# A change to a kernel

A Trainium2 kernel in raw Bass. Each change is traced through the code before it is run; then its result is given, and at the end why.

## The inputs

From the reference program:

~~~python
D_MODEL = 1024
BATCH = 1
SEQ = 256
DEPTH = 2
N_MIXERS = 2
N_CONV_LAYERS = (DEPTH + 1) // 2
N_ATTN_LAYERS = DEPTH // 2
N_HEADS = 16
HEAD_DIM = D_MODEL // N_HEADS
MOBA_BLOCK = 256
MOBA_TOP_K = 3
Q_CHUNK = 64
CONV_WIDTH = 31
D_FF = 4 * D_MODEL
N_MOD = 6
EPS = 1e-6
GRID_W = 64
CTX_LEN = 256
CHUNK = 128
A_WIDTH = 2 * D_MODEL
A_GROUPS = 8
A_GW = A_WIDTH // A_GROUPS
HEAD_DIM_2 = 64
N_HEADS_2 = D_MODEL // HEAD_DIM_2
N_KV_HEADS = N_HEADS_2 // 4
GQA_GROUP = N_HEADS_2 // N_KV_HEADS
B_WIDTH = N_HEADS_2 * HEAD_DIM_2
KV_WIDTH = N_KV_HEADS * HEAD_DIM_2
WINDOW = 128
ATT_BLOCK = 128
BAND = ATT_BLOCK + 2 * WINDOW
ROPE_AXIS_DIM = HEAD_DIM_2 // 2
ROPE_BASE = 10000.0
LN_EPS = 1e-5
NEG_INF = -1e30
_drawn_inputs = setup_inputs
def setup_inputs(seed=0):
    out = dict(first_inputs(seed))
    for name, value in second_inputs(seed + 1).items():
        if name != "x":
            out[name + "_2"] = value
    return out
def setup_inputs(seed=0):
    import zlib
    import numpy as np
    out = dict(_drawn_inputs(seed))
    spreads = {}
    factors = {'conv_b_in': 8.0,
     'conv_dw_b': 7.645,
     'conv_ln_b': 8.0,
     'conv_b_out': 8.0,
     'attn_q_norm_g': 8.0,
     'attn_k_norm_g': 6.382,
     'ctx_2': 8.0,
     'c_ctx_2': 4.108,
     'ada_b_2': 8.0,
     'ln_b_2': 4.027,
     'a_ln_g_2': 8.0,
     'a_ln_b_2': 8.0,
     'a_b_s_2': 8.0,
     'b_w_in_2': 2.703,
     'b_sink_2': 64.0,
     'b_w_out_2': 2.768}
    for name, (base, spread) in spreads.items():
        noise = np.random.default_rng([zlib.crc32(name.encode()), seed]).standard_normal(out[name].shape)
        drawn = base * np.exp(spread * noise) if base else spread * noise
        out[name] = __import__('jax').numpy.asarray(drawn.astype(out[name].dtype))
    for name, factor in factors.items():
        out[name] = (out[name] * factor).astype(out[name].dtype)
    return out
~~~

## The kernel

This version passes the check below. Parts that the changes do not touch are left out, as marked.

~~~python
import math
from contextlib import ExitStack
import numpy as np
import concourse.bass as bass
from concourse import mybir
P = 128
D = 1024
KT = D // P
T = 256
UC = 256
UNIT = KT * UC
RING = 4
SPLITS = 2
PAIRS = 3
HEADS = 16
DH = D // HEADS
# ... lines 17 to 24 left out
EPS = 1e-6
# ... lines 26 to 36 left out
UNITS = []
for j in range(4):
    UNITS += [("conv_a", j), ("conv_g", j)]
CONV_OUT = len(UNITS)
UNITS += [("conv_out", j) for j in range(4)]
MLP0 = len(UNITS)
UNITS += mlp_units(0)
QKV = len(UNITS)
# ... lines 45 to 47 left out
MLP1 = len(UNITS)
# ... lines 49 to 57 left out
MIX_B = len(UNITS)
# ... lines 59 to 62 left out
NW = len(UNITS)
VECTORS = [(block, layer, part) for block, parts in ((1, 6), (2, 3)) for layer in range(2)
           for part in range(parts)]
VEC = {v: i for i, v in enumerate(VECTORS)}
MOD_BEFORE = [0] * NW
# ... lines 68 to 74 stand in the diff
    46, 47, 48, 49, 50, 51, 52, 53,
    55, 56, 62, 64,
    66, 68, 71, 73, 76, 78, 81, 83,
    94, 95, 96, 97,
# ... lines 79 to 136 left out
XU_A = XU_MLP1 + 32
XU_B = XU_A + 32
SET = [KT * i for i in range(12)]
FIRST_OF_SET = {0: 0, CONV_OUT: 1, MLP0: 2, QKV: 3, WO: 4, MLP1: 5, MIX_A: 7, MIX_B: 8, B_OUT: 10}
# ... lines 141 to 155 stand in the diff
for _name, _k in (
    ("ada_b", 96), ("ada_b_2", 48), ("mix_g", 16), ("mlp_g", 16),
    ("conv_b_in", 16), ("conv_dw", STEPS * SHIFTS * KT), ("conv_dw_b", 8), ("conv_ln_g", 8), ("conv_ln_b", 8),
    ("conv_b_out", 8), ("qn_g", 1), ("kn_g", 1), ("ln_g_2", 16), ("ln_b_2", 16), ("a_ln_g", 16),
# ... lines 160 to 174 left out
    return sum(1 for u in UNITS[:w] if u[0] == "w1")
def head_of(k, off):
    return 4 * (2 * (k // 4) + off) + k % 4
def build(nc, stream, cols_in, cond_in, const_in, x_in, ctx_in, ws_in, bs_in, out):
    with ExitStack() as ctx:
        def sb(name, shape, dt=F32):
            return ctx.enter_context(nc.sbuf_tensor(name, shape, dt))
        def sem(name):
            return ctx.enter_context(nc.semaphore(name))
# ... lines 184 to 190 left out
        V = sb("V", [P, 8192])
        HT = sb("HT", [P, KT * T])
# ... lines 193 to 204 left out
        neg_sink = sb("neg_sink", [P, HEADS])
        gain3 = sb("gain3", [P, 2, KT])
        shift3 = sb("shift3", [P, 2, KT])
        mod1 = sb("mod1", [P, 12, KT])
        mod2 = sb("mod2", [P, 6, 2, KT])
        gate_b = sb("gate_b", [P, KT])
        rows = sb("rows", [P, 3, T])
        bst = sb("bst", [P, 4, 4, 6])
# ... lines 213 to 218 stand in the diff
        XH, XL = X_both[:, 0], X_both[:, 1]
        FH, FL = F_both[:, 0], F_both[:, 1]
        def stat_rows(n):
# ... lines 222 to 227 stand in the diff
        slopes = con[0:HEADS, CONST["slopes"]:CONST["slopes"] + 1]
        block_mask = con[:, CONST["block"]:CONST["block"] + CHANS]
        perm = con[:, CONST["perm"]:CONST["perm"] + P]
        alibi = SM[:, 1, 0:3 * P]
# ... lines 232 to 234 left out
        rq = rows[0:HEADS, 0, :]
# ... lines 236 to 238 left out
        def cl(name, i=0, n=1):
            return col[:, COLS[name] + i:COLS[name] + i + n]
        U = V[:, 0:KT * (T + PAD)].rearrange("p (k t) -> p k t", k=KT)
        CV = V[:, 2304:2304 + 2048].rearrange("p (k t) -> p k t", k=KT)
        TS = V[:, 4352:4352 + 2048].rearrange("p (k t) -> p k t", k=KT)
# ... lines 244 to 253 left out
        ROPED = [(Q[:, 2 * j:2 * j + 2, :], Q_hi[:, 2 * j:2 * j + 2, :], Q_lo[:, 2 * j:2 * j + 2, :])
# ... lines 255 to 258 left out
        H = HT[:, :].rearrange("p (k t) -> p k t", k=KT)
# ... lines 260 to 295 left out
        dot_done = sem("dot_done")
        mod_step = sem("mod_step")
        sq_ready = sem("sq_ready")
# ... lines 299 to 304 stand in the diff
        h_scaled = sem("h_scaled")
        h_final = sem("h_final")
        acts_hi = sem("acts_hi")
        acts_lo = sem("acts_lo")
        x_updated = sem("x_updated")
        drained = {"act": sem("drained_act"), "dve": sem("drained_dve"), "x": x_updated,
                   "value": sem("drained_values"),
                   "sum": sem("blocks_summed")}
# ... lines 313 to 315 left out
        diag_ready = sem("diag_ready")
        u_shifted = [sem(f"u_shifted{b}") for b in range(2)]
        conv_summed = sem("conv_summed")
# ... lines 319 to 325 stand in the diff
        f_sq = sem("f_sq")
        f_lo = sem("f_lo")
        q_sum = sem("q_sum")
# ... lines 329 to 374 left out
        roped_hi = sem("roped_hi")
        roped_lo = sem("roped_lo")
        block = ctx.enter_context(nc.Block())
# ... lines 378 to 384 stand in the diff
                c = UNIT * AHEAD[w]
                return [m[:, c:c + UNIT].rearrange("p (k c) -> p k c", k=KT) for m in (FH, FL)]
            return w_hi[:, w % SPLITS], w_lo[:, w % SPLITS]
# ... lines 388 to 395 left out
        def tiles(w, n):
            return pair(w).rearrange("p (i t) -> p i t", i=2)[:, :, 0:n]
        A_OUT_2 = UNITS.index(("a_out", 1, 0))
        @block.sync
        def _(sp):
# ... lines 401 to 403 left out
            for n in range(NS):
# ... lines 405 to 407 left out
                if n in SHIFT_AT:
                    j = SHIFT_AT.index(n)
                    sp.wait_ge(drained["dve"], DRAINED[2 * j + 1][1])
                    if j >= 2:
                        sp.wait_ge(conv_summed, j - 1)
# ... lines 413 to 440 left out
            for k in range(0, KT, 2):
                sp.wait_ge(h_final, k + 2)
                sp.dma_start(out[:, k:k + 2, :], H[:, k:k + 2, :]).then_inc(out_stored, 16)
            sp.wait_ge(out_stored, 16 * (KT // 2))
        @block.scalar
        def _(act):
            A = nc.scalar.activation
            def split_hi(w):
                n = WHERE[w]
                act.wait_ge(slot_loaded[n % RING], 16 * (n // RING + 1))
                if w >= SPLITS:
                    act.wait_ge(unit_done, w - 4 if w in AHEAD else w - SPLITS + 1)
                A(halves(w)[0].rearrange("p k c -> p (k c)"), raw[:, n % RING, :],
                  ACT.Copy).then_inc(weight_hi, 1)
            def squares(n, src, dst, ready, tiles_=range(KT)):
                for k in tiles_:
                    ready(k)
                    A(dst[:, k, :], src[:, k, :], ACT.Square).then_inc(sq_ready, 1)
            def rstd(n):
# ... lines 460 to 469 stand in the diff
                    act.wait_ge(h_scaled, first + k + 1)
                    A(XH[:, k, c:c + T], src[:, k, :], ACT.Identity, bias=bias(k))\
                        .then_inc(acts_hi, 1)
            def modulated_hi(m, src, c, which):
                for k in which:
                    A(XH[:, k, c:c + T], src[:, k, :], ACT.Identity, bias=mod2[:, 0, m, k:k + 1],
                      scale=mod2[:, 1, m, k:k + 1]).then_inc(acts_hi, 1)
            def shift_copies(j):
                act.wait_ge(drained["dve"], DRAINED[2 * j + 1][1])
                if j >= 2:
                    act.wait_ge(conv_summed, j - 1)
# ... lines 481 to 485 left out
            def conv_copy(j):
                act.wait_ge(conv_summed, j + 1)
                for i in range(2):
                    A(CV[:, 2 * j + i, :], conv_bank(j)[:, i, :], ACT.Identity,
                      bias=cl("conv_dw_b", 2 * j + i)).then_inc(conv_copied, 1)
            def copy_block(w):
# ... lines 492 to 499 left out
                elif UNITS[w - 2][0] == "w2" and u[0] in ("w1", "w2"):
                    act.wait_ge(x_updated, X_DONE[w - 2])
                A(dst, tiles(w, 2 * T)[:, :, T:2 * T], ACT.Copy).then_inc(block_copied, 1)
# ... lines 503 to 512 left out
            def drain(w):
# ... lines 514 to 519 left out
                elif w in JOINED:
                    act.wait_ge(drained["sum"], DRAINED[w][1])
                elif w in LAST:
                    act.wait_ge(half_done, LAST.index(w) + 1)
# ... lines 524 to 526 left out
                if kind == "conv_g":
                    j = u[1]
                    for i in range(2):
                        if j >= 1:
                            act.wait_ge(drained["dve"], DRAINED[w - 2][1])
                        A(EV[:, j % 2, i * T:(i + 1) * T], tiles(w, T)[:, i, :], ACT.Sigmoid,
                          bias=cl("conv_b_in", 8 + 2 * j + i)).then_inc(gate_sigmoid, 1)
                elif kind == "conv_out":
# ... lines 535 to 538 left out
                    for i in range(2):
# ... lines 540 to 544 left out
                        ins = A(e[:, i * T:(i + 1) * T], tiles(w, T)[:, i, :], ACT.Identity,
                                bias=gate_b[:, k:k + 1], scale=mod1[:, 2, k:k + 1])
# ... lines 547 to 612 left out
                if kind in ("k", "v"):
                    if w == QKV + 4:
                        act.wait_ge(q_prep, 2)
                        A(rq, rq, ACT.Sqrt).then_inc(q_rstd, 1)
                    if kind == "v" and u[1] == 0:
                        act.wait_ge(k_prep, 2)
                        A(rk, rk, ACT.Sqrt).then_inc(k_rstd, 1)
                    if kind == "v" and u[1] == 2:
                        nc.scalar.preload_act_table(ACT.Exp)
            def attention_1(a, b):
                for p in range(a, b):
                    if 5 <= p < KT + 5:
                        k = p - 5
                        act.wait_ge(alibi_out, k + 1)
                        A(XH[:, k, 0:T], misc[:, k % 2, 0:T], ACT.Copy).then_inc(acts_hi, 1)
                    if p < KT:
                        b = p % 3
                        for off in range(2):
                            for t, (a, c) in enumerate(((0, P), (P, 3 * P))):
                                i = 2 * off + t
                                act.wait_ge(alibi_max, 4 * p + i + 1)
                                A(S1[off][:, b, a:c], S1[off][:, b, a:c], ACT.Exp,
                                  bias=sm[:, b, i:i + 1], scale=-1.0,
                                  accum_out=sm[:, b, 4 + i:5 + i]).then_inc(alibi_exp, 1)
                    if 2 <= p < KT + 2:
                        h = p - 2
                        act.wait_ge(alibi_turned, 2 * h + 1)
                        A(PT1[0][:, h % 2, :], prod[:, 1, 0:3 * P], ACT.Copy).then_inc(alibi_copied_act, 1)
                    if p == KT + 2:
                        split_hi(WO + 1)
            def roped_tiles_hi(a, b):
                for n in range(a, b):
                    src, hi, _ = ROPED[n]
                    act.wait_ge(roped, 3 * (n + 1))
                    A(hi, src, ACT.Copy).then_inc(roped_hi, 1)
            def attention_2(a, b):
                for p in range(a, b):
                    if p == 2:
                        roped_tiles_hi(4, 5)
                    if p >= 6 and p % 2 == 0:
                        k = (p - 6) // 2
                        act.wait_ge(o_gated, k + 1)
                        A(XH[:, k, 0:T], H[:, k, :], ACT.Copy).then_inc(acts_hi, 1)
# ... lines 656 to 670 left out
            def boundary(n):
                if n in (MLP0, QKV, MLP1):
                    i, s, shift = {MLP0: (2, 2, 3), QKV: (3, 3, 6), MLP1: (4, 5, 9)}[n]
                    rstd(i)
                    act.wait_ge(unit_done, n)
                    biased_hi(i, s, lambda k: mod1[:, shift, k:k + 1])
# ... lines 677 to 694 stand in the diff
                    act.wait_ge(row_sums, 1)
                    act.wait_ge(f_lo, 32)
                    A(RSB, misc[:, :, :].rearrange("p a (b c) -> p (a b) c", c=P), ACT.Copy)\
                        .then_inc(row_copied, 1)
                    act.wait_ge(acts_lo, SET[8])
                    A(X[:, :, :], X[:, :, :], ACT.Copy, scale=ALPHA).then_inc(x_scaled, 1)
                elif n == MIX_B:
                    squares(5, X, H, lambda k: act.wait_ge(centred, 8 + k + 1))
# ... lines 703 to 707 left out
            A(cond_t[:, 0, :], cond[:, 0, :], ACT.Sigmoid).then_inc(cond_sigmoid, 1)
            act.wait_ge(params_loaded, 32)
            A(beta_x[:, :], cl("ln_b_2", 0, 8), ACT.Copy, scale=ALPHA).then_inc(beta_ready, 1)
# ... lines 711 to 714 left out
            for s in range(NW + 2):
# ... lines 716 to 743 left out
                if s == COND_2_UNIT - 3:
                    act.wait_ge(cond_loaded, 32)
                    A(cond_t, cond_2, ACT.Sigmoid).then_inc(cond_sigmoid, 1)
                if s == MIX_B + 2:
                    squares(6, C, H2, lambda k: act.wait_ge(centred, 16 + k + 1))
# ... lines 749 to 803 left out
        def _(dve):
            vec = nc.vector
            stt, ts, tt = vec.scalar_tensor_tensor, vec.tensor_scalar, vec.tensor_tensor
            count = {"x": 0, "mod": 0, "dots": 0}
            def split_lo(w):
                n = WHERE[w]
                hi, lo = halves(w)
                dve.wait_ge(weight_hi, w if w in AHEAD else w + 2 if w + 1 in AHEAD else w + 1)
                ins = tt(lo.rearrange("p k c -> p (k c)"), raw[:, n % RING, :],
                         hi.rearrange("p k c -> p (k c)").bitcast(F32), ALU.subtract)
                if w in AHEAD:
                    assert WHERE[w] == WHERE[w - 1] + 1
                    ins.then_inc(ahead_split, 1)
                    dve.wait_ge(ahead_split, sorted(AHEAD).index(w) + 1)
                else:
                    ins.then_inc(unit_consumed, 2 if w + 1 in AHEAD else 1)
# ... lines 820 to 823 left out
            def dots(n, pieces=(0, 1)):
# ... lines 825 to 827 left out
                got = dot[:, vi % 2]
                if quarter == 0 and vi >= 2 and 0 in pieces:
                    dve.wait_ge(mod_step, MOD_DONE[vi - 2])
                for i in pieces:
                    k = 2 * quarter + i
                    w = raw[:, n % RING, i * D:(i + 1) * D]
                    if block_no == 2:
                        vec.tensor_tensor_reduce(scrap, w, cond[:, 0, :], 1.0, 0.0, ALU.mult, ALU.add,
                                                 got[:, 0, k:k + 1]).then_inc(dot_done, 1)
# ... lines 837 to 852 left out
            def finish_vector(vi):
                block_no, layer, part = VECTORS[vi]
                dve.wait_ge(unit_consumed, LAST_CHUNK[vi] + 1)
                if block_no == 1:
                    got = dot[:, vi % 2, 0, :]
                    m = mod1[:, 6 * layer + part, :]
                    b = cl("ada_b", 8 * (6 * layer + part), 8)
                    if part in (1, 4):
                        step(stt(out=m, in0=got, scalar=1.0, in1=b, op0=ALU.add, op1=ALU.add))
                        dve.wait_ge(mod_step, count["mod"])
# ... lines 863 to 865 left out
                    if layer == 0 and part == 2:
                        dve.wait_ge(mod_step, count["mod"])
                        step(tt(gate_b[:, :], m, cl("conv_b_out", 0, 8), ALU.mult))
                else:
                    for i in range(2):
                        got = dot[:, vi % 2, i, :]
# ... lines 872 to 874 left out
                    if (layer, part) == (1, 1):
                        dve.wait_ge(mod_step, count["mod"])
# ... lines 877 to 880 left out
                        dve.wait_ge(mod_step, count["mod"])
# ... lines 882 to 884 left out
            def update_x(ins_of):
                if count["x"] >= 1:
                    dve.wait_ge(x_updated, max(1, count["x"] - 7))
                ins_of().then_inc(x_updated, 1)
                count["x"] += 1
            def centre(n, src):
                m = LN_INDEX[n]
                mu, _, _, bank = stat_rows(n)
                dve.wait_ge(stat_done, MEAN_DONE[n])
                ts(mu, bank[:, T:2 * T], 1.0 / D, None, ALU.mult).then_inc(mean_ready, 1)
# ... lines 895 to 900 stand in the diff
                if n in BY_TOKEN:
                    var, bank = token_rs[:, :], misc[:, :, 0]
# ... lines 903 to 909 stand in the diff
                    dve.wait_ge(conv_summed, 1)
                taps = cl("conv_dw", DIAGS * j, DIAGS)
# ... lines 912 to 923 stand in the diff
                    if k >= a + 1:
                        dve.wait_ge(acts_hi, SET[s] + k)
                        stt(out=XL[:, k - 1, c:c + T], in0=dst[:, k - 1, :], scalar=bias(k - 1),
                            in1=XH[:, k - 1, c:c + T].bitcast(F32), op0=ALU.add, op1=ALU.subtract)\
                            .then_inc(acts_lo, 1)
            def modulate_and_split(s, m, src, c, first, a):
                for k in range(a, a + 3):
                    if k < a + 2:
                        ts(H[:, k, :], src[:, k, :], mod2[:, 1, m, k:k + 1],
                           mod2[:, 0, m, k:k + 1], ALU.mult, ALU.add).then_inc(h_scaled, 1)
                    if k >= a + 1:
                        dve.wait_ge(h_scaled, first + k)
                        dve.wait_ge(acts_hi, SET[s] + k)
                        tt(XL[:, k - 1, c:c + T], H[:, k - 1, :], XH[:, k - 1, c:c + T].bitcast(F32),
                           ALU.subtract).then_inc(acts_lo, 1)
            def join(w):
# ... lines 940 to 945 left out
                tt(dst, tiles(w, T), dst, ALU.add).then_inc(drained["sum"], 1)
            def drain(w):
# ... lines 948 to 970 left out
                elif kind == "w1":
# ... lines 972 to 975 left out
                    tt(fl, ei, fh.bitcast(F32), ALU.subtract).then_inc(f_lo, 1)
                elif kind in ("w2", "wo", "b_out"):
# ... lines 978 to 980 left out
                    for i in range(2):
                        k = 2 * j + i
                        if w in JOINED:
                            dve.wait_ge(drained["sum"], DRAINED[w][1])
                        elif w in LAST and i == 0:
                            dve.wait_ge(half_done, LAST.index(w) + 1)
# ... lines 987 to 1055 left out
            def roped_tiles_lo(a, b):
                for n in range(a, b):
                    src, hi, lo = ROPED[n]
# ... lines 1059 to 1133 left out
            def attention_1(a, b):
                dve.wait_ge(params_loaded, 112)
                for p in range(a, b):
                    if p >= 5 and p < KT + 5:
                        k = p - 5
                        dve.wait_ge(acts_hi, SET[4] + k + 1)
                        tt(XL[:, k, 0:T], misc[:, k % 2, 0:T], XH[:, k, 0:T].bitcast(F32),
                           ALU.subtract).then_inc(acts_lo, 1)
# ... lines 1142 to 1154 left out
                    if 1 <= p <= KT:
                        e = (p - 1) % 3
                        dve.wait_ge(alibi_exp, 4 * p)
                        vec.reciprocal(sm[:, e, 8:12], sm[:, e, 4:8]).then_inc(alibi_inverse, 1)
                        dve.wait_ge(alibi_inverse, p)
                        for t, (a, c) in enumerate(((0, P), (P, 3 * P))):
                            m = S1[0][:, e, a:c]
                            ts(m, m, sm[:, e, 8 + t:9 + t], None, ALU.mult).then_inc(alibi_scaled_dve, 1)
# ... lines 1163 to 1167 left out
            def attention_2(a, b):
                dve.wait_ge(sink_negated, 1)
                for p in range(a, b):
# ... lines 1171 to 1181 left out
                    if 1 <= p <= HEADS:
                        e = (p - 1) % 3
                        dve.wait_ge(pair_exp, 2 * p)
                        vec.reciprocal(sm[:, e, 4:6], sm[:, e, 2:4]).then_inc(pair_inverse, 1)
                        dve.wait_ge(pair_inverse, p)
                        m = S2[0][:, e, 0:512]
                        ts(m, m, sm[:, e, 4:5], None, ALU.mult).then_inc(scaled_dve, 1)
                    if p == 2:
                        roped_tiles_lo(4, 5)
                    if p >= 5 and p % 2 == 1:
                        k = (p - 5) // 2
                        dve.wait_ge(pair_out, 2 * (k + 1))
                        tt(H[:, k, :], misc[:, k % 2, 0:T], SZ[:, k, :], ALU.mult).then_inc(o_gated, 1)
                    if p >= 6 and p % 2 == 0:
                        k = (p - 6) // 2
                        dve.wait_ge(acts_hi, SET[10] + k + 1)
                        tt(XL[:, k, 0:T], H[:, k, :], XH[:, k, 0:T].bitcast(F32), ALU.subtract)\
                            .then_inc(acts_lo, 1)
            def boundary(n):
                if n in (0, MLP0, QKV, MLP1):
                    i, s, scale, shift = {0: (0, 0, 1, 0), MLP0: (2, 2, 4, 3), QKV: (3, 3, 7, 6),
                                          MLP1: (4, 5, 10, 9)}[n]
                    if n:
                        variance(i, EPS)
# ... lines 1206 to 1224 stand in the diff
                elif n == WO:
                    attention_1(2, KT + 6)
                elif n == MIX_B:
                    centre(5, X)
                    variance(5, LN_EPS)
                    scale_and_split(5, 8, X, H, lambda k: gain3[:, 0, k:k + 1],
# ... lines 1231 to 1233 left out
            vec.memset(U[:, :, 0:PAD], 0.0).then_inc(padded, 1)
# ... lines 1235 to 1237 left out
            tt(gqk[:, :], cl("qn_g"), cl("kn_g"), ALU.mult).then_inc(gqk_ready, 1)
            dve.wait_ge(gqk_ready, 1)
            at = 0
            for s in range(NW + 2):
# ... lines 1242 to 1248 left out
                if s < NW:
                    while at < WHERE[s]:
                        dots(at)
                        at += 1
                        if at == 5:
# ... lines 1254 to 1260 stand in the diff
                    dve.wait_ge(mod_step, count["mod"])
                    boundary(0)
                if s - 2 in JOINED:
                    join(s - 2)
# ... lines 1265 to 1285 left out
                if s in (MIX_B + 6, MIX_B + 7):
                    for k in range(4 * (s - (MIX_B + 6)), 4 * (s - (MIX_B + 5))):
                        stt(out=X[:, k, :], in0=X[:, k, :], scalar=cl("ln_g_2", k),
                            in1=stat_rows(5)[2], op0=ALU.mult, op1=ALU.mult).then_inc(x_restored, 1)
                if s > 1 and s - 1 in FIRST_OF_SET:
                    dve.wait_ge(mod_step, max(1, count["mod"]))
# ... lines 1292 to 1299 left out
                if 0 <= s - (CTX_AT + 4) < 4:
                    j = s - (CTX_AT + 4)
                    dve.wait_ge(x_updated, XU_A - 8 + 2 * (j + 1))
                    dve.wait_ge(unit_done, UNITS.index(("w1", 1, 3, 3)) + 1)
                    modulate_and_split(7, 0, X, 0, 48, 2 * j)
            centre(7, X)
            variance(7, LN_EPS)
            dve.wait_ge(rstd_ready, 8)
            for k in range(KT):
                scale_tile(7, k, X, H, lambda k: cl("ln_g_2", 8 + k))
# ... lines 1310 to 1322 stand in the diff
            def early_sums(n, j):
                which = (2 * j, 2 * j + 1)
                if n == 5:
                    for m, src in enumerate((X, C)):
                        sum_tiles(m, T, src,
                                  lambda k: pe.wait_ge(x_updated, XU_A + 16 + 4 * (j + 1)), which)
                elif n == 7:
                    pe.wait_ge(o_gated, KT)
                    sum_tiles(0, T, X, lambda k: pe.wait_ge(x_updated, XU_B + k + 1), which)
                else:
                    for k in which:
                        pe.wait_ge(sq_ready, 8 * n + k + 1)
                        for b in range(2):
                            ins = mm(misc[:, b, 0:1], H[:, k, P * b:P * (b + 1)], ones[:, 0:1],
                                     start=(k == 0), stop=(k == KT - 1), skip_group_check=True)
                    if k == KT - 1:
                        ins.then_inc(stat_done, 1)
            def keep_busy(w, count):
                for _ in range(count):
                    mm(tiles(w, T)[:, 0, :], ones, con[:, 0:T], start=True, stop=True)
# ... lines 1343 to 1356 stand in the diff
                            ins = mm(conv_bank(j)[CHANS * g:CHANS * (g + 1), i, :],
# ... lines 1358 to 1366 stand in the diff
                return mm(out, lhs_lo, rhs_hi, start=False, stop=stop)
            def joined(out, lhs_hi, lhs_lo, rhs, start, stop):
                mm(out.rearrange("p (h t) -> p h t", h=2), lhs_hi, rhs, start=start, stop=stop)
                return mm(out[:, 0:T], lhs_lo, rhs[:, 0, :], start=False, stop=stop, skip_group_check=True)
            def unit(w):
# ... lines 1372 to 1374 left out
                if w >= PAIRS and kind != "a_v":
                    who, n = DRAINED[w - PAIRS]
                    if UNITS[w - PAIRS] == ("a_v", 5):
                        n = 14
                    pe.wait_ge(drained[who], n)
                wh, wl = halves(w)
                s = FIRST_OF_SET.get(w)
# ... lines 1382 to 1390 stand in the diff
                    if s is not None:
                        pe.wait_ge(acts_lo, SET[s] + k + 1)
                if kind == "a_v":
# ... lines 1394 to 1399 left out
                    for t, k in order:
                        if h == 0 and k == 0:
                            if c >= 2:
                                pe.wait_ge(drained["value"], 4 * (c - 2) + value_order(c - 2).index(t) + 1)
# ... lines 1404 to 1606 left out
            def boundary(n):
                if n in (MLP0, QKV, MLP1):
                    for j in (2, 3):
                        early_sums({MLP0: 2, QKV: 3, MLP1: 4}[n], j)
                elif n == CONV_OUT:
# ... lines 1612 to 1620 stand in the diff
                    pe.wait_ge(params_loaded, 112)
                    for g in range(2):
                        ins = mm(misc[:, g, :], ones, WS[:, 4 * g:4 * (g + 1), :], start=True, stop=True)
                    ins.then_inc(row_sums, 1)
                elif n == MIX_B:
# ... lines 1626 to 1653 left out
def _units(f):
# ... lines 1655 to 1657 left out
    rows = np.concatenate([np.arange(DH * h, DH * (h + 1)) for h in order])
# ... lines 1659 to 1661 left out
    A = 2 * D
# ... lines 1663 to 1754 left out
def kernel(**inputs):
# ... lines 1756 to 1774 left out
    got = np.asarray(r.results[0]["out_features"])
    return np.ascontiguousarray(got.transpose(1, 0, 2).reshape(D, T).T)[None]
~~~

## The check

Each version is built for the chip and then run in the instruction-level simulator with its race detector on. The run must end, and the outputs must be finite and agree with the reference within bounds. A version can fail by a data race, a semaphore race, a deadlock, NaN or inf, wrong values, a read of memory that it has not written, or a refusal by the build. The simulator fills memory that was never written with NaN and refuses most reads of bytes that still belong to an earlier tile. The race detector takes semaphore waits and drains, with what follows from them, as order. Queue order serves between TensorE's matmuls and transposes, except in the row-tile case below; on another engine it does not order a compute instruction's write after an earlier compute instruction's read, whatever the distance. It also counts as data races, when nothing orders them, two engines on one PSUM bank and 32-partition quadrant, reads included; two matmuls from different row tiles of one tiling mode into one bank and quadrant; and two Pool instructions in which different Q7 cores both read or both write the same 16 partitions, the cores being counted from each operand's start partition. A wait on an engine's compute instruction covers its earlier compute instructions. Most reads of SBUF or PSUM bytes last written under another tensor's name are refused, padding included.

## Change 1, to the kernel above

~~~diff
--- before.py
+++ after.py
@@ -68,7 +68,7 @@
 MOD_BEFORE[0] = 8
 for s in (
     3, 3, 5, 6, 8, 8, 9, 9,
-    9, 9, 10, 11,
+    9, 10, 11, 12,
     14, 15, 17, 19,
     21, 23, 25, 27, 29, 31, 33, 35,
     37, 39, 41, 42,
@@ -141,15 +141,21 @@
 AHEAD = {MLP0 + 1: 1, QKV + 1: 0, MLP1 + 1: 1}
 BEHIND = (WO + 1, B_OUT + 1)
 LAST = [MLP0 - 1, QKV - 1, MLP1 - 1]
-KEEP_BUSY = {0: 6, CONV_OUT: 16, MLP0: 2, QKV: 2, MLP1: 2, MIX_B: 8}
-BY_TOKEN = (2, 3, 4)
+KEEP_BUSY = {0: 6, CONV_OUT: 2, MLP0: 2, QKV: 2, MLP1: 2, MIX_B: 8}
+FIRST_MEAN = {1: 4}
+BY_TOKEN = (1, 2, 3, 4)
+SPREAD_IN = {CONV_OUT: (1, 6), MLP0: (2, 3), QKV: (3, 3), MLP1: (4, 3)}
 LAST_UPDATE = {}
 for _first, _norm in ((CONV_OUT, 2), (QKV - 4, 3), (WO, 4), (MIX_B - 4, 5), (B_OUT, 7)):
     for j in range(4):
         LAST_UPDATE[_first + j] = (_norm, j)
 LN_INDEX = {1: 0, 5: 1, 6: 2, 7: 3}
-MEAN_DONE = {1: 2, 5: 7, 6: 8, 7: 11}
-STAT_DONE = [1, 3, 4, 5, 6, 9, 10, 12]
+STAT_ORDER = [("var", 0), ("var", 1), ("var", 2), ("var", 3), ("var", 4), ("mean", 5), ("mean", 6), ("var", 5), ("var", 6), ("mean", 7), ("var", 7)]
+MEAN_DONE = {n: STAT_ORDER.index(("mean", n)) + 1 for n in LN_INDEX if n not in FIRST_MEAN}
+STAT_DONE = [STAT_ORDER.index(("var", n)) + 1 for n in range(8)]
+VAR_DONE = [sum(5 if n in FIRST_MEAN else 2 for n in range(m + 1)) for m in range(8)]
+FIRST_INDEX = {n: i for i, n in enumerate(FIRST_MEAN)}
+REST_DONE = {n: sum(3 if m == 1 else 1 for m in FIRST_MEAN if m <= n) for n in FIRST_MEAN}
 LAST_XU = {2: XU_CONV, 3: XU_MLP0 + 24, 4: XU_WO}
 COLS = {}
 _c = 0
@@ -213,6 +219,7 @@
         mv = sb("mv", [P, 4, 2])
         vr = sb("vr", [P, 4])
         token_rs = sb("token_rs", [P, 2])
+        token_d = sb("token_d", [P, 2, 2])
         sm = sb("sm", [P, 3, 12])
         prod = ctx.enter_context(nc.psum_tensor("prod", [P, PAIRS, 1024], F32))
         misc = ctx.enter_context(nc.psum_tensor("misc", [P, 2, 512], F32))
@@ -222,6 +229,9 @@
             if n == 6:
                 return GX[:, 0:T], GX[:, T:2 * T], GX[:, 2 * T:3 * T], misc[:, 1, :]
             return rows[:, 0, :], rows[:, 1, :], rows[:, 2, :], misc[:, 0, :]
+        first_mu, rest = rows[:, 0, :], rows[:, 1, :]
+        def rs_row(n):
+            return misc[:, 1 if n in FIRST_MEAN else 0, T:2 * T]
         ident = con[:, CONST["ident"]:CONST["ident"] + P]
         ones = con[:, CONST["ones"]:CONST["ones"] + P]
         head_ones = con[:, CONST["head_ones"]:CONST["head_ones"] + P]
@@ -299,6 +309,13 @@
         stat_done = sem("stat_done")
         mean_ready = sem("mean_ready")
         centred = sem("centred")
+        first_summed = sem("first_summed")
+        rest_added = sem("rest_added")
+        rest_summed = sem("rest_summed")
+        rest_turned = sem("rest_turned")
+        squares_added = sem("squares_added")
+        recentred = sem("recentred")
+        conv_half = sem("conv_half")
         var_prep = sem("var_prep")
         rstd_ready = sem("rstd_ready")
         rstd_spread = sem("rstd_spread")
@@ -319,7 +336,6 @@
         conv_copied = sem("conv_copied")
         padded = sem("padded")
         gate_sigmoid = sem("gate_sigmoid")
-        silu_sigmoid = sem("silu_sigmoid")
         silu_done = sem("silu_done")
         y_ready = sem("y_ready")
         f_hi = sem("f_hi")
@@ -378,7 +394,7 @@
         def pair(w):
             return prod[:, w % PAIRS, :]
         def conv_bank(j):
-            bank = prod[:, 2, 0:2 * T] if j == 2 else misc[:, min(j, 1), :]
+            bank = prod[:, 2 if j == 2 else 0, 0:2 * T] if j >= 2 else misc[:, j, :]
             return bank.rearrange("p (i t) -> p i t", i=2)
         def halves(w):
             if w in AHEAD:
@@ -460,10 +476,14 @@
                 _, var, rs, _ = stat_rows(n)
                 if n in BY_TOKEN:
                     var = rs = token_rs[:, :]
-                if n not in (2, 3, 4):
+                if n not in (2, 3, 4) and n not in FIRST_MEAN:
                     nc.scalar.preload_act_table(ACT.Sqrt)
-                act.wait_ge(var_prep, 2 * (n + 1))
+                act.wait_ge(var_prep, VAR_DONE[n])
                 A(rs, var, ACT.Sqrt).then_inc(rstd_ready, 1)
+            def square_pairs(n, src, which):
+                for k in which:
+                    act.wait_ge(centred, 8 * LN_INDEX[n] + k + 2)
+                    A(H[:, k:k + 2, :], src[:, k:k + 2, :], ACT.Square).then_inc(sq_ready, 2)
             def biased_hi(n, s, bias, src=H, c=0, first=None, which=range(KT)):
                 first = 8 * n if first is None else first
                 for k in which:
@@ -677,18 +697,18 @@
                 elif n == 0:
                     biased_hi(0, 0, lambda k: mod1[:, 0, k:k + 1])
                 elif n == CONV_OUT:
-                    conv_copy(2)
-                    conv_copy(3)
-                    squares(1, CV, H, lambda k: act.wait_ge(centred, k + 1))
+                    nc.scalar.preload_act_table(ACT.Sqrt)
+                    square_pairs(1, CV, (0, 2, 4))
+                    squares(1, CV, H, lambda k: act.wait_ge(centred, k + 1), (6, 7))
                     rstd(1)
-                    for k in range(KT + 2):
+                    for k in range(KT + 1):
                         if k < KT:
                             act.wait_ge(h_scaled, 8 + k + 1)
-                            A(TS[:, k, :], H[:, k, :], ACT.Sigmoid, bias=cl("conv_ln_b", k))\
-                                .then_inc(silu_sigmoid, 1)
-                        if k >= 2:
-                            act.wait_ge(silu_done, k - 1)
-                            A(XH[:, k - 2, 0:T], TS[:, k - 2, :], ACT.Copy).then_inc(acts_hi, 1)
+                            A(TS[:, k, :], H[:, k, :], ACT.Silu, bias=cl("conv_ln_b", k))\
+                                .then_inc(silu_done, 1)
+                        if k >= 1:
+                            act.wait_ge(silu_done, k)
+                            A(XH[:, k - 1, 0:T], TS[:, k - 1, :], ACT.Copy).then_inc(acts_hi, 1)
                 elif n == WO:
                     attention_1(2, KT + 5)
                 elif n == MIX_A:
@@ -895,6 +915,49 @@
                 dve.wait_ge(mean_ready, m + 1)
                 for k in range(KT):
                     tt(src[:, k, :], src[:, k, :], mu, ALU.subtract).then_inc(centred, 1)
+            def take_first_mean(n, src, count):
+                dve.wait_ge(first_summed, FIRST_INDEX[n] + 1)
+                ts(first_mu, misc[:, 0, T:2 * T], 1.0 / (P * FIRST_MEAN[n]), None, ALU.mult).then_inc(mean_ready, 1)
+                dve.wait_ge(mean_ready, LN_INDEX[n] + 1)
+                for k in range(0, count, 2):
+                    tt(src[:, k:k + 2, :], src[:, k:k + 2, :], first_mu.unsqueeze(1).broadcast_to([P, 2, T]),
+                       ALU.subtract).then_inc(centred, 2)
+            def add_squares(n, which):
+                got = 3 * FIRST_INDEX[n]
+                for i in which:
+                    if i > 0:
+                        dve.wait_ge(squares_added, got + i)
+                    dve.wait_ge(sq_ready, 8 * n + (4, 6, 7)[i])
+                    a, b = ((0, 2), (0, 2), (0, 1))[i]
+                    c = (2, 4, 6)[i]
+                    tt(H[:, a:b, :], H[:, a:b, :], H[:, c:c + b - a, :], ALU.add).then_inc(squares_added, 1)
+            def take_rest_mean(n, src, eps):
+                m = FIRST_INDEX[n]
+                off = misc[:, 0, T:2 * T].unsqueeze(1).broadcast_to([P, 2, T])
+                def recentre(k):
+                    stt(out=src[:, k:k + 2, :], in0=off, scalar=-1.0 / D, in1=src[:, k:k + 2, :],
+                        op0=ALU.mult, op1=ALU.add).then_inc(recentred, 1)
+                done = VAR_DONE[n] - 5
+                dve.wait_ge(rest_summed, m + 1)
+                recentre(0)
+                mean, less = token_d[:, 0, :], token_d[:, 1, :]
+                dve.wait_ge(rest_turned, m + 1)
+                ts(mean, misc[:, :, 1], 1.0 / D, None, ALU.mult).then_inc(var_prep, 1)
+                dve.wait_ge(var_prep, done + 1)
+                stt(out=less, in0=mean, scalar=-1.0, in1=mean, op0=ALU.mult, op1=ALU.mult).then_inc(var_prep, 1)
+                dve.wait_ge(var_prep, done + 2)
+                ts(less, less, eps, None, ALU.add).then_inc(var_prep, 1)
+                dve.wait_ge(var_prep, done + 3)
+                dve.wait_ge(stat_done, STAT_DONE[n])
+                stt(out=token_rs[:, :], in0=misc[:, :, 0], scalar=1.0 / D, in1=less, op0=ALU.mult, op1=ALU.add)\
+                    .then_inc(var_prep, 1)
+                dve.wait_ge(var_prep, done + 4)
+                vec.reciprocal(token_rs[:, :], token_rs[:, :]).then_inc(var_prep, 1)
+                for k in (2, 4, 6):
+                    recentre(k)
+            def add_rest(n, src):
+                dve.wait_ge(x_updated, {5: XU_A + 30, 7: XU_B + 8}[n])
+                tt(rest, src[:, 6, :], src[:, 7, :], ALU.add).then_inc(rest_added, 1)
             def variance(n, eps):
                 _, var, _, bank = stat_rows(n)
                 dve.wait_ge(stat_done, STAT_DONE[n])
@@ -903,7 +966,7 @@
                 else:
                     bank = bank[:, 0:T]
                 ts(var, bank, 1.0 / D, eps, ALU.mult, ALU.add).then_inc(var_prep, 1)
-                dve.wait_ge(var_prep, 2 * n + 1)
+                dve.wait_ge(var_prep, VAR_DONE[n] - 1)
                 vec.reciprocal(var, var).then_inc(var_prep, 1)
             def build_blocks(j):
                 if j == 3:
@@ -912,12 +975,14 @@
                 tt(DG[j], block_mask.unsqueeze(1).broadcast_to([P, DIAGS, CHANS]),
                    taps.unsqueeze(2).broadcast_to([P, DIAGS, CHANS]), ALU.mult).then_inc(diag_ready, 1)
             def scale_tile(n, k, src, dst, gain):
+                if n in FIRST_MEAN:
+                    dve.wait_ge(recentred, 4 * FIRST_INDEX[n] + k // 2 + 1)
                 stt(out=dst[:, k, :], in0=src[:, k, :], scalar=gain(k),
-                    in1=misc[:, 0, T:2 * T] if n in BY_TOKEN else stat_rows(n)[2], op0=ALU.mult, op1=ALU.mult).then_inc(h_scaled, 1)
+                    in1=rs_row(n) if n in BY_TOKEN else stat_rows(n)[2], op0=ALU.mult, op1=ALU.mult).then_inc(h_scaled, 1)
             def scale_and_split(n, s, src, dst, gain, bias, c=0, a=0, b=KT):
                 dve.wait_ge(rstd_ready, n + 1)
                 if n in BY_TOKEN:
-                    dve.wait_ge(rstd_spread, n - 1)
+                    dve.wait_ge(rstd_spread, BY_TOKEN.index(n) + 1)
                 for k in range(a, b + 1):
                     if k < b:
                         scale_tile(n, k, src, dst, gain)
@@ -1206,19 +1271,34 @@
                     scale_and_split(i, s, X, H, lambda k: mod1[:, scale, k:k + 1],
                                     lambda k: mod1[:, shift, k:k + 1])
                 elif n == CONV_OUT:
-                    centre(1, CV)
-                    variance(1, EPS)
-                    dve.wait_ge(rstd_ready, 2)
-                    for k in range(KT + 3):
+                    def take_conv(k):
+                        stt(out=CV[:, k, :], in0=conv_bank(k // 2)[:, k % 2, :], scalar=cl("conv_dw_b", k),
+                            in1=first_mu, op0=ALU.add, op1=ALU.subtract).then_inc(centred, 1)
+                        dve.wait_ge(centred, k + 1)
+                    dve.wait_ge(conv_copied, 4)
+                    take_first_mean(1, CV, 4)
+                    dve.wait_ge(conv_summed, 3)
+                    take_conv(4)
+                    take_conv(5)
+                    tt(rest, CV[:, 4, :], CV[:, 5, :], ALU.add).then_inc(rest_added, 1)
+                    split_lo(CONV_OUT + 1)
+                    add_squares(1, (0, 1))
+                    dve.wait_ge(conv_half, 1)
+                    take_conv(6)
+                    dve.wait_ge(rest_added, 1)
+                    tt(rest, rest, CV[:, 6, :], ALU.add).then_inc(rest_added, 1)
+                    add_squares(1, (2,))
+                    dve.wait_ge(conv_summed, 4)
+                    take_conv(7)
+                    dve.wait_ge(rest_added, 2)
+                    tt(rest, rest, CV[:, 7, :], ALU.add).then_inc(rest_added, 1)
+                    take_rest_mean(1, CV, EPS)
+                    dve.wait_ge(rstd_spread, 1)
+                    for k in range(KT + 2):
                         if k < KT:
                             scale_tile(1, k, CV, H, lambda k: cl("conv_ln_g", k))
-                        if 1 <= k < KT + 1:
-                            i = k - 1
-                            dve.wait_ge(silu_sigmoid, i + 1)
-                            stt(out=TS[:, i, :], in0=H[:, i, :], scalar=cl("conv_ln_b", i),
-                                in1=TS[:, i, :], op0=ALU.add, op1=ALU.mult).then_inc(silu_done, 1)
-                        if k >= 3:
-                            i = k - 3
+                        if k >= 2:
+                            i = k - 2
                             dve.wait_ge(acts_hi, SET[1] + i + 1)
                             tt(XL[:, i, 0:T], TS[:, i, :], XH[:, i, 0:T].bitcast(F32),
                                ALU.subtract).then_inc(acts_lo, 1)
@@ -1254,7 +1334,7 @@
                             variance(0, EPS)
                     if s in BESIDE:
                         dots(BESIDE[s], (0,))
-                    if s not in AHEAD and s not in BEHIND:
+                    if s not in AHEAD and s not in BEHIND and s != CONV_OUT + 1:
                         split_lo(s)
                     at += 2 if s in BESIDE else 1
                 if s == 0:
@@ -1310,13 +1390,32 @@
         @block.tensor
         def _(pe):
             mm = nc.tensor.matmul
-            def sum_tiles(bank, c, src, ready, which=range(KT)):
+            def sum_tiles(bank, c, src, ready, which=range(KT), count=KT, done=stat_done):
                 for k in which:
                     ready(k)
                     ins = mm(misc[:, bank, c:c + T], ones, src[:, k, :], start=(k == 0),
-                             stop=(k == KT - 1), skip_group_check=True)
-                if k == KT - 1:
-                    ins.then_inc(stat_done, 1)
+                             stop=(k == count - 1), skip_group_check=True)
+                if k == count - 1:
+                    ins.then_inc(done, 1)
+            def token_columns(n):
+                def column(c, src, b, start, stop):
+                    return mm(misc[:, b, c:c + 1], src[:, P * b:P * (b + 1)], ones[:, 0:1],
+                              start=start, stop=stop, skip_group_check=True)
+                m = FIRST_INDEX[n]
+                pe.wait_ge(squares_added, 3 * (m + 1))
+                for b in range(2):
+                    for k in range(2):
+                        column(0, H[:, k, :], b, k == 0, False)
+                pe.wait_ge(rest_added, REST_DONE[n])
+                mm(misc[:, 0, T:2 * T], ones, rest, start=True, stop=True, skip_group_check=True)\
+                    .then_inc(rest_summed, 1)
+                for b in range(2):
+                    ins = column(1, rest, b, True, True)
+                ins.then_inc(rest_turned, 1)
+                pe.wait_ge(sq_ready, 8 * (n + 1))
+                for b in range(2):
+                    ins = column(0, H[:, KT - 1, :], b, False, True)
+                ins.then_inc(stat_done, 1)
             def sum_squares(n, src, which=range(KT)):
                 sum_tiles(1 if n == 6 else 0, 0, src,
                           lambda k: pe.wait_ge(sq_ready, 8 * n + k + 1), which)
@@ -1343,14 +1442,12 @@
             def spread_rstd(n):
                 pe.wait_ge(rstd_ready, n + 1)
                 for b in range(2):
-                    ins = mm(misc[:, 0, T + P * b:T + P * (b + 1)], token_rs[:, b:b + 1].broadcast_to([P, P]),
+                    ins = mm(rs_row(n)[:, P * b:P * (b + 1)], token_rs[:, b:b + 1].broadcast_to([P, P]),
                              ident, start=True, stop=True)
                 ins.then_inc(rstd_spread, 1)
             def conv(j):
                 pe.wait_ge(diag_ready, j + 1)
                 pe.wait_ge(u_shifted[j % 2], 16 * SHIFTS * SHIFTS * (j // 2 + 1))
-                if j == 3:
-                    pe.wait_ge(conv_copied, 4)
                 for i in range(2):
                     for q in range(STEPS):
                         for g in range(SHIFTS):
@@ -1358,9 +1455,12 @@
                                      DG[j][:, SHIFTS * (STEPS * i + q) + g, :],
                                      U4[j % 2][:, i, g, SHIFTS * q:SHIFTS * q + T],
                                      start=(q == 0), stop=(q == STEPS - 1), skip_group_check=True)
+                    if j == 3 and i == 0:
+                        ins.then_inc(conv_half, 1)
                 ins.then_inc(conv_summed, 1)
             def conv_sums(j):
-                sum_tiles(0, T, CV, lambda k: pe.wait_ge(conv_copied, 2 * (j + 1)), (2 * j, 2 * j + 1))
+                sum_tiles(0, T, CV, lambda k: pe.wait_ge(conv_copied, 2 * (j + 1)), (2 * j, 2 * j + 1),
+                          FIRST_MEAN[1], first_summed)
             def three(out, lhs_hi, lhs_lo, rhs_hi, rhs_lo, start, stop):
                 mm(out, lhs_hi, rhs_hi, start=start, stop=False)
                 mm(out, lhs_hi, rhs_lo, start=False, stop=False)
@@ -1382,9 +1482,10 @@
                 if kind == "b_k":
                     pe.wait_ge(acts_lo, SET[10])
                 keep_busy(w, KEEP_BUSY.get(w, 0))
-                if w in (MLP0, QKV, MLP1):
-                    spread_rstd({MLP0: 2, QKV: 3, MLP1: 4}[w])
-                    keep_busy(w, 3)
+                if w in SPREAD_IN:
+                    n, count = SPREAD_IN[w]
+                    spread_rstd(n)
+                    keep_busy(w, count)
                 if w == 0:
                     pe.wait_ge(unit_consumed, WHERE[0] + 1)
                 def ready(k):
@@ -1612,9 +1713,7 @@
                     conv(2)
                     conv_sums(1)
                     conv(3)
-                    conv_sums(2)
-                    conv_sums(3)
-                    sum_squares(1, H)
+                    token_columns(1)
                 elif n == WO:
                     attention_1(2, KT + 4)
                 elif n == MIX_A:
~~~

### Trace

1. Hunks in diff order.
 - `MOD_BEFORE`: one chunk moves from 9 to 10, one from 10 to 11, one from 11 to 12.
 - Constants: `KEEP_BUSY[CONV_OUT]` 16 to 2; `FIRST_MEAN`, `BY_TOKEN` with 1, `SPREAD_IN`, `STAT_ORDER`, `VAR_DONE`, `REST_DONE`.
 - `token_d`, a 16-byte-per-partition SBUF tensor.
 - `first_mu`, `rest` (`rows` 0 and 1) and `rs_row`.
 - Seven new semaphores; `silu_sigmoid` removed.
 - `conv_bank`: j=3 moves from `misc` bank 1 to `prod[:, 0, 0:512]`.
 - ACT: `rstd`, `square_pairs`, Silu in place of Sigmoid plus multiply, `conv_copy(2)` and `(3)` dropped.
 - DVE: `take_first_mean`, `add_squares`, `take_rest_mean`, `add_rest`, a new CONV_OUT boundary, `split_lo(9)` moved.
 - PE: `sum_tiles`, `token_columns`, `spread_rstd`, `conv_half`, and the j=3 wait on `conv_copied` removed.

2. `MOD_BEFORE` and counts. The tuple keeps its length, so the chunk total is the same. The last of those four chunks is now before unit 12 = MLP0, not before 13, so `assert WHERE[w] == WHERE[w - 1] + 1` for 13 still holds. The code that calls `finish_vector` for it is left out. The tail line `dve.wait_ge(mod_step, max(1, count["mod"]))` precedes the boundary at s=13, one step after the chunk is read at s=12.

3. `stat_done`. Norm 1 now increments it once, at the end of `token_columns`, where it used to do so twice. `STAT_ORDER` gives var 0..4 = 1..5, mean 5 = 6, mean 6 = 7, var 5 = 8, var 6 = 9, mean 7 = 10, var 7 = 11. Each later value is one lower than before, which agrees.

4. `var_prep`. `take_rest_mean` makes five increments: mean, less, less, token_rs, reciprocal. `VAR_DONE` = 2, 7, 9, 11 and so on. For norm 1, `done` = 2 and the waits are 3, 4, 5, 6; `rstd(1)` waits for 7. These agree. `rstd_spread` for norm 1 is 1, then norms 2, 3, 4 wait for 2, 3, 4 through `BY_TOKEN.index(n) + 1`. This closes.

5. `centred` and `sq_ready`. `take_first_mean` adds 2 and 2, and `take_conv` 4..7 adds one each, so the total is 8. `square_pairs` waits for 2, 4, 6, then tiles 6 and 7 wait for 7 and 8. `sq_ready` moves from 8 to 10, 12, 14, 15, 16. `add_squares` waits for 12, 14, 15. It folds tiles 2,3 and 4,5 into 0,1, and tile 6 into 0. PE sums `H[0]`, `H[1]` and `H[7]`, which is all eight squares.

6. Could `recentre` overwrite CV while ACT still reads it for a square? Pair 0 follows `add_squares(1, (2,))`, which saw `sq_ready` 15. Pairs 2, 4, 6 follow `dve.wait_ge(stat_done, STAT_DONE[n])`, and PE had waited for `sq_ready` 16 before that increment. This closes. The writes of `H` by `scale_tile` follow `rstd_spread`, which PE raises after its reads of `H`.

7. Would the moved `split_lo(9)` deadlock? `weight_hi` 10 needs `split_hi(9)`, which waits for `unit_done` 8, units 0 to 7. None of those depends on the CONV_OUT boundary. DVE reaches the split before `add_squares`. No cycle shows in the printed lines.

8. Is `prod[:, 0, 0:512]` free when `conv(3)` writes it? Its last user is unit 6 (6 % 3 = 0), a conv_a unit. `conv(3)` waits for `u_shifted[1]`, and the shifts of j=3 wait for `drained["dve"]` at `DRAINED[7]`. The next user, unit 9, follows unit 8, whose `acts_lo` waits come after `take_conv(7)`. `keep_busy(8, 2)` touches `prod` 2, last read by `take_conv(5)`, which comes before `rest_added` 3, for which PE has waited. This closes.

9. Who shares the bank inside `conv(3)`? `conv_bank(3)` is 512 fp32 = 2048 bytes per partition, starting at `prod` slot 0. A slot is 1024 fp32, two banks. `rearrange("p (i t) -> p i t", i=2)` puts i=0 at columns 0:256 and i=1 at 256:512 of that one bank. PE runs i=0 over `STEPS` and `SHIFTS`, and the last matmul does `ins.then_inc(conv_half, 1)`. It then goes straight on with i=1 into columns 256:512, with no wait in between.

10. The DVE side: `dve.wait_ge(conv_half, 1)` and then `take_conv(6)`, which reads `conv_bank(3)[:, 0, :]`, columns 0:256 of the same bank on all 128 partitions. Does anything else put this read after the i=1 matmuls? The earlier waits are `conv_summed` 3, `sq_ready` 14, `rest_added` and `squares_added`. The wait `dve.wait_ge(conv_summed, 4)` comes only after `take_conv(6)`. Nor do the i=1 matmuls wait for DVE: their last waits were `diag_ready` and `u_shifted` at the head of `conv(3)`. So the two accesses have no order either way. The Trainium skill's PSUM page says that a PE write and a VectorE read on one bank and quadrant collide even at disjoint columns. The groups `CHANS*g` of i=1 together cover all partitions, so the quadrants are shared. This is a PSUM bank conflict.

11. The same pattern recurs in `token_columns`. PE raises `rest_summed` and then writes `misc[:, 0, 1:2]` by `column(1, rest, 0, ...)`, while DVE, after `rest_summed`, reads `misc[:, 0, T:2 * T]` in `recentre(0)`. That is bank 0 of `misc` from both engines, with no wait between them. Likewise, after `rest_turned` DVE reads `misc[:, :, 1]` while PE writes column 0 by `column(0, H[:, KT - 1, :], b, False, True)`, which waits only for `sq_ready` 16, an ACT count. Two more unordered pairs.

12. Accumulation bits in `misc` bank 0. In `token_columns`, `mm(..., rest, start=True)` and `column(1, rest, b, True, True)` come between `column(0, H[:, 0..1])` and `column(0, H[:, 7], b, False, True)`. The skill says that a `first_mm` clears the bits of the whole bank on the quadrants written, so if `start=True` sets that flag the last column matmul would overwrite the sums of `H[0]` and `H[1]`. The variance would then be that of tile 7 only, which is a value fault for both halves. It shows only in the final comparison, after the conflicts of steps 9 to 11.

13. Weighing. The counts of steps 3 to 5 agree and the deadlock suspicion closes. The first fault met is step 10: the DVE read after `conv_half` against the i=1 matmuls in one bank, unordered on every schedule. The pairs of step 11 follow, and the wrong variance of step 12 comes later still. The forecast is a data race through a PSUM bank conflict.

Verdict before the run: it fails with a data race (chance of passing: 4 in 100).

### Result

The version failed with a data race.

~~~text
PsumBankConflict: PSUM bank conflict (core 0): DVE READ(prod) and the earlier PE WRITE(prod) both use PSUM bank 0, partitions 0-31, and nothing orders them: the earlier instruction is PE instruction #635 and engine DVE is only synchronized with PE instructions through #626.
Prior Instruction I-5167 :  PE Matmult out=[dt.float32@prod_set+256:[[3072, 32], [1, 256]]] in=[dt.float32@F_both_set+5240:[[8192, 128], [1, 256]], dt.float32@C_set+1280:[[2048, 128], [1, 32]]] start_tensor_calc=False stop_tensor_calc=False tile_size=(128, 32) tile_position=(0, 0) 
Current Instruction I-2431 : DVE TensorScalarPtr wait:S[conv_half]>=1 out=[dt.float32@V_set+3840:[[8192, 128], [1, 256]]] in=[dt.float32@prod_set:[[3072, 128], [1, 256]], dt.float32@col_set+454:[[562, 128], [1, 1]], dt.float32@rows_set:[[768, 128], [1, 256]]] op0=AluOpType.add reverse0=False op1=AluOpType.subtract reverse1=False apply_transpose=False is_tensor_scalar_addr=False is_scalar_tensor_tensor=True is_tensor_tensor_scan=False negate_second_output=False  update:S[centred]++1
~~~

## Trying a fix

Step 10 found it: I-2431 is `take_conv(6)`, writing V+3840 and reading `prod_set` after `conv_half`; I-5167, PE #635, writes `prod_set+256`, the i=1 half, while DVE knows PE only through #626. Steps 11 and 12 name the same slip in `misc`, also mended here.

~~~diff
--- before.py
+++ after.py
@@ -395,5 +395,7 @@
             return prod[:, w % PAIRS, :]
         def conv_bank(j):
-            bank = prod[:, 2 if j == 2 else 0, 0:2 * T] if j >= 2 else misc[:, j, :]
+            if j == 3:
+                return prod[:, 0, :].rearrange("p (i t) -> p i t", i=2)[:, :, 0:T]
+            bank = prod[:, 2, 0:2 * T] if j == 2 else misc[:, j, :]
             return bank.rearrange("p (i t) -> p i t", i=2)
         def halves(w):
@@ -934,5 +936,5 @@
             def take_rest_mean(n, src, eps):
                 m = FIRST_INDEX[n]
-                off = misc[:, 0, T:2 * T].unsqueeze(1).broadcast_to([P, 2, T])
+                off = prod[:, 1, 0:T].unsqueeze(1).broadcast_to([P, 2, T])
                 def recentre(k):
                     stt(out=src[:, k:k + 2, :], in0=off, scalar=-1.0 / D, in1=src[:, k:k + 2, :],
@@ -943,5 +945,5 @@
                 mean, less = token_d[:, 0, :], token_d[:, 1, :]
                 dve.wait_ge(rest_turned, m + 1)
-                ts(mean, misc[:, :, 1], 1.0 / D, None, ALU.mult).then_inc(var_prep, 1)
+                ts(mean, prod[:, 1, 2 * T:2 * T + 2], 1.0 / D, None, ALU.mult).then_inc(var_prep, 1)
                 dve.wait_ge(var_prep, done + 1)
                 stt(out=less, in0=mean, scalar=-1.0, in1=mean, op0=ALU.mult, op1=ALU.mult).then_inc(var_prep, 1)
@@ -1408,8 +1410,9 @@
                         column(0, H[:, k, :], b, k == 0, False)
                 pe.wait_ge(rest_added, REST_DONE[n])
-                mm(misc[:, 0, T:2 * T], ones, rest, start=True, stop=True, skip_group_check=True)\
+                mm(prod[:, 1, 0:T], ones, rest, start=True, stop=True, skip_group_check=True)\
                     .then_inc(rest_summed, 1)
                 for b in range(2):
-                    ins = column(1, rest, b, True, True)
+                    ins = mm(prod[:, 1, 2 * T + b:2 * T + b + 1], rest[:, P * b:P * (b + 1)], ones[:, 0:1],
+                             start=True, stop=True, skip_group_check=True)
                 ins.then_inc(rest_turned, 1)
                 pe.wait_ge(sq_ready, 8 * (n + 1))
~~~

The halves of `conv(3)` now fill two banks of slot 0. The row sum and the turned columns take one bank each of slot 1, whose unit 7 is drained before the j=3 shifts and whose next user, unit 10, follows the `acts_lo` waits of unit 8. The squares keep `misc` column 0 with no foreign `start=True` between. No count or space changes. Left-out lines using slot 1, the moved `split_lo`, or Silu values are the remaining risk. Chance of passing: 80 in 100.

The patched version passed the check.

The pass confirms that the patch cures the reported fault, and by the diff the early read of the i=0 half stays in place; it was not run on a chip. "Steps 11 and 12 name the same slip in `misc`" is false of step 12, which is about cleared accumulation bits. Moving the rest sum and its columns to slot 1 removes both, but no run tested that part alone. It gives up no overlap in the printed lines.

## Why change 1 failed

The check's description and the PSUM page count bank and 32-partition quadrant, whatever the columns. Before the change, the j=3 result was read by `conv_copy(3)`, whose wait for `conv_summed` 4 came after both halves; `conv_half` took that order away. A chip would be harmed where the two overlap: the PSUM page measured `PSUM_COLLISION` and wrong data in the reader, disjoint columns included.

The trace in hindsight. Step 10 decided it, on step 9's layout, and the message confirms that pair. One detail of step 10 is false: it lists `rest_added` among the waits before `take_conv(6)`, but the first `dve.wait_ge(rest_added, 1)` comes after that call. The verdict does not rest on it.

The faults of step 11 were never reported, since the run of the failing version ended earlier. They hold by the printed code, and the patched version has neither: the rest sum is in `prod[:, 1, 0:T]`, its turned columns are in the other bank of that slot, and PE writes tile 7's squares to `misc`.

Step 12 was not shown by a run either and rests on `start=True` setting `first_mm`. In the patched version no other group starts in the two `misc` banks between the column sums of `H[0]`, `H[1]` and `H[7]`.

Steps 2, 7 and 8 lean partly on left-out lines.

To carry over. When a semaphore is moved to the middle of a PE group so that VectorE or ScalarE can read the finished half early, check in bytes whether the unfinished half lies in the same 2 KiB PSUM bank and quadrant; disjoint columns do not separate the two engines.
